# A change to a kernel

A Trainium2 kernel in raw Bass. Each change is traced through the code before it is run; then its result is given, and at the end why.

## The inputs

From the reference program:

~~~python
D_MODEL = 2048
BATCH = 1
SEQ = 256
DEPTH = 1
CHUNK = 64
D_MIX = D_MODEL
D_LRU = D_MIX // 2
N_LRU_HEADS = 8
LRU_HEAD_DIM = D_LRU // N_LRU_HEADS
D_SC = D_MIX - D_LRU
N_SC_GROUPS = 16
SC_GROUP_DIM = D_SC // N_SC_GROUPS
LRU_CONV_W = 4
SC_CONV_W = 3
RG_C = 8.0
D_FF = 5632
EPS = 1e-6
D_IN = 2 * D_LRU + 3 * D_SC
kernel_name = "hybrid_rglru_shortconv_macaron_block"
_drawn_inputs = setup_inputs
def setup_inputs(seed: int = 0) -> dict:
    key = jax.random.key(seed)
    ks = jax.random.split(key, 32)
    f32 = jnp.float32
    def nrm(k, shape, fan_in):
        return jax.random.normal(k, shape, f32) * (fan_in ** -0.5)
    def gain(k, shape):
        return 1.0 + 0.05 * jax.random.normal(k, shape, f32)
    L = DEPTH
    u = jax.random.uniform(ks[20], (L, D_LRU), f32, 0.9, 0.999)
    a0 = u ** (1.0 / RG_C)
    lam = jnp.log(a0) - jnp.log1p(-a0)
    return {
        "x": jax.random.normal(ks[0], (BATCH, SEQ, D_MODEL), f32),
        "ffn1_pre_g": gain(ks[1], (L, D_MODEL)),
        "ffn1_w_gate": nrm(ks[2], (L, D_MODEL, D_FF), D_MODEL),
        "ffn1_w_up": nrm(ks[3], (L, D_MODEL, D_FF), D_MODEL),
        "ffn1_w_down": nrm(ks[4], (L, D_FF, D_MODEL), D_FF),
        "ffn1_post_g": gain(ks[5], (L, D_MODEL)),
        "mix_pre_g": gain(ks[6], (L, D_MODEL)),
        "w_in": nrm(ks[7], (L, D_MODEL, D_IN), D_MODEL),
        "lru_conv_w": nrm(ks[8], (L, LRU_CONV_W, D_LRU), LRU_CONV_W),
        "lru_conv_b": 0.01 * jax.random.normal(ks[9], (L, D_LRU), f32),
        "lru_w_r": nrm(ks[10], (L, N_LRU_HEADS, LRU_HEAD_DIM, LRU_HEAD_DIM), LRU_HEAD_DIM),
        "lru_b_r": 0.01 * jax.random.normal(ks[11], (L, N_LRU_HEADS, LRU_HEAD_DIM), f32),
        "lru_w_i": nrm(ks[12], (L, N_LRU_HEADS, LRU_HEAD_DIM, LRU_HEAD_DIM), LRU_HEAD_DIM),
        "lru_b_i": 0.01 * jax.random.normal(ks[13], (L, N_LRU_HEADS, LRU_HEAD_DIM), f32),
        "lru_lambda": lam,
        "sc_conv_w": nrm(ks[14], (L, SC_CONV_W, D_SC), SC_CONV_W),
        "w_out": nrm(ks[15], (L, D_MIX, D_MODEL), D_MIX),
        "mix_post_g": gain(ks[16], (L, D_MODEL)),
        "ffn2_pre_g": gain(ks[17], (L, D_MODEL)),
        "ffn2_w_gate": nrm(ks[18], (L, D_MODEL, D_FF), D_MODEL),
        "ffn2_w_up": nrm(ks[19], (L, D_MODEL, D_FF), D_MODEL),
        "ffn2_w_down": nrm(ks[21], (L, D_FF, D_MODEL), D_FF),
        "ffn2_post_g": gain(ks[22], (L, D_MODEL)),
    }
def setup_inputs(seed=0):
    import zlib
    import numpy as np
    out = dict(_drawn_inputs(seed))
    spreads = {}
    factors = {'lru_conv_b': 3.309, 'lru_b_r': 64.0, 'lru_b_i': 52.549, 'ffn2_post_g': 3.577}
    for name, (base, spread) in spreads.items():
        noise = np.random.default_rng([zlib.crc32(name.encode()), seed]).standard_normal(out[name].shape)
        drawn = base * np.exp(spread * noise) if base else spread * noise
        out[name] = __import__('jax').numpy.asarray(drawn.astype(out[name].dtype))
    for name, factor in factors.items():
        out[name] = (out[name] * factor).astype(out[name].dtype)
    return out
~~~

## The kernel

This version passes the check below. Parts that the changes do not touch are left out, as marked.

~~~python
import concourse.bass as bass
from concourse import mybir
from contextlib import ExitStack
import math
P = 128
TOK = 2
W = 512
GK = 2
SLOTS = 4
EPS = 1e-6
def hybrid_block_kernel(nc, x, f1_pre, f1_wg, f1_wu, f1_wd, f1_post, mix_pre, w_in, conv_w, conv_b,
                        w_r, b_r, w_i, b_i, lam, sc_w, w_out, mix_post, f2_pre, f2_wg, f2_wu, f2_wd,
# ... lines 13 to 37 left out
    before, uses, last_use, count = [], [], [None] * SLOTS, [0] * SLOTS
# ... lines 39 to 108 left out
    with ctx:
# ... lines 110 to 218 left out
        def bank(n, width=W, start=0):
# ... lines 220 to 278 left out
        unit_hi, unit_lo = sem("unit_hi"), sem("unit_lo")
        unit_used = sem("unit_used")
        sums_done = sem("sums_done")
        t_hi_done, t_lo_done = sem("t_hi_done"), sem("t_lo_done")
        bank_done = sem("bank_done")
        m1_out = sem("m1_out")
        evac = sem("evac")
        act_ready = sem("act_ready")
        pair_hid = sem("pair_hid")
        hT_out = sem("hT_out")
        x32_done = sem("x32_done")
        form_sum, form_hi, form_lo = sem("form_sum"), sem("form_hi"), sem("form_lo")
        resid_kept, resid_back = sem("resid_kept"), sem("resid_back")
        d_full = [sem(f"d_full{n}") for n in range(4)]
        d_hi_done, d_lo_done, d_used = sem("d_hi_done"), sem("d_lo_done"), sem("d_used")
        d_sums = sem("d_sums")
        d_b12 = [sem(f"d_b12_{n}") for n in range(2)]
        d_pair = [sem(f"d_pair{n}") for n in range(2)]
        d_u1 = sem("d_u1")
        dsum_hi_done, dsum_lo_done = sem("dsum_hi_done"), sem("dsum_lo_done")
        d_form, d_form_hi, d_form_lo = sem("d_form"), sem("d_form_hi"), sem("d_form_lo")
        n1_done, n1_out = sem("n1_done"), sem("n1_out")
        n6_done, n7_done = sem("n6_done"), sem("n7_done")
        rest_ready = sem("rest_ready")
        rest_added = sem("rest_added")
        kept_out = sem("kept_out")
        pair_done = sem("pair_done")
        def seven(q, p):
            return p in SEVEN[q[1]]
        def d_loaded(f, p):
            loads = [32 if g in DS else 16 for g in range(p % 4, NU, 4)]
            return f * sum(loads) + sum(loads[:p // 4 + 1])
        def pair_sem(f, g):
            return (ds_count(f, g) - 1) % 2
        def d_pair_sum(f, g):
            n = (ND - NF_D) * f + DS.index(g)
            return d_pair[n % 2], 16 * (n // 2 + 1)
        def u1_by_dve(f, g):
            return g >= GF and g in DS
        def u1_count(f, g):
            return NF_D * f + DS.index(g) - (ND - NF_D) + 1
        def d_pairs(f, g):
            return 16 * ((ds_count(f, g) - 1) // 2 + 1)
        def d_count(f, p):
            return NU * f + p + 1
        def ds_count(f, p):
            return ND * f + DS.index(p) + 1
        def unit_count(f, q, p):
            return lin(q, GP, UNITS * f + p + 1)
        def turns(q, a, b):
            it, c = q
            return b if isinstance(it, int) else it * a + b
        def seven_place(q, p):
            return first_seven[q[1]] + SEVEN[q[1]].index(p)
        def seven_count(f, q, p):
            return turns(q, turn_sevens, NS * f + seven_place(q, p) + 1)
        def sums_count(f, q, p, back=0):
            return turns(q, 2 * turn_sevens, 2 * (NS * f + seven_place(q, p) + 1) - back)
        def seven_sem(q, p):
            return seven_place(q, p) % 2
        def pair_count(f, q, p):
            units = [p in SEVEN[c] for c in range(HALVES)]
            return turns(q, 16 * sum(units[1:1 + TURN]), 16 * (sum(units) * f + sum(units[:q[1] + 1])))
        def raw_loads(c, p):
            return [32 if r in SEVEN[c] else 16 for r in range(p % 4, p + 1, 4)]
        def raw_count(f, q, p):
            halves = [sum(raw_loads(c, p % 4 + 4)) for c in range(HALVES)]
            return turns(q, sum(halves[1:1 + TURN]),
                         sum(halves) * f + sum(halves[:q[1]]) + sum(raw_loads(q[1], p)))
        def two_back(f, q, p):
            n = seven_place(q, p) - 2
            c = max(c for c in range(HALVES) if first_seven[c] <= n)
            return unit_count(f, (q[0], c), SEVEN[c][n - first_seven[c]])
        BLOCKS = [(0, 0), (0, 1), (1, 0), (1, 1), (0, 2), (0, 3), (1, 2), (1, 3)]
        NBLK = len(BLOCKS)
        CONV_W, CONV_B, B_R, B_I, LAM, SC_W = (
            3 * KD + HEADS * n for n in (0, TAPS_A, TAPS_A + 1, TAPS_A + 2, TAPS_A + 3, TAPS_A + 4))
        HI_FIRST = ("split:0 hi:0 split:1 hi:1 split:2 split:3 hi:2 hi:3 split:4 hi:4 split:5 hi:5 "
                    "split:6 split:7 hi:6 hi:7")
        LO_FIRST = HI_FIRST.replace("hi", "lo")
# ... lines 359 to 367 stand in the diff
        Z = [(kind, jc) for kinds in (("gate", "lru"), ("c", "x", "b")) for jc in range(JC) for kind in kinds]
        Z_COL = {kind: n * DL for n, kind in enumerate(("lru", "gate", "b", "c", "x"))}
        NZ = len(Z)
        Z_SCALE = {(q + 1, 3 if q else 5): q for q in range(NZ)}
        Z_TAKE = {(q + 2, 0): q for q in range(NZ - 1)}
        del Z_TAKE[8, 0]
        Z_TAKE[8, 3] = 6
        Z_TAKE[NZ, 5] = NZ - 1
        Y_PART = {(6, 6): 0, (8, 0): 1, (8, 5): 2, (NZ, 5): 3}
        block = ctx.enter_context(nc.Block())
        @block.sync
        def _(sync):
            def load(pl, j, src):
                s = pl.slot(j)
                if not pl.first(j):
                    sync.wait_ge(lo_ready, pl.freed(j))
                sync.dma_start(raw[:, s], src).then_inc(raw_full[s], 16)
            def load_gain(g, first=0, end=D):
                sync.dma_start(gpost[:, first:end], g[:, first:end].broadcast_to([P, end - first])).then_inc(gpost_in, 16)
            def load_small_b():
                row = 0
                for a, n in ((mix_pre[0].rearrange("(k p) -> k p", p=P), KD), (f2_pre[0].rearrange("(k p) -> k p", p=P), KD)):
                    sync.dma_start(small_b[row:row + n, :], a).then_inc(small_b_in, 16)
                    row += n
                for a, n in ((conv_w[0].rearrange("t (k p) -> (t k) p", p=P), TAPS_A),
                             (conv_b[0].rearrange("(k p) -> k p", p=P), 1), (b_r[0], 1), (b_i[0], 1),
                             (lam[0].rearrange("(k p) -> k p", p=P), 1),
                             (sc_w[0].rearrange("t (k p) -> (t k) p", p=P), TAPS_B)):
                    sync.dma_start(small_b[row:row + n * HEADS, :], a).then_inc(small_b_in, 16)
                    row += n * HEADS
            def load_chunk(pl, w, c, js):
                for j in js:
                    load(pl, j, w[:, GK * j:GK * j + GK, columns(c)])
            def ffn(f):
                up, down = starts[f"up{f + 1}"], starts[f"down{f + 1}"]
                w_gate, w_up, w_down = ffn_w[f]
                for j in range(GP):
                    load_chunk(Place(up), w_gate, 0, [j])
                    for k in (X_LOADS[j] if f == 0 else ()):
                        t, c = BLOCKS[k]
                        sync.dma_start(resid[:, t, columns(c)], x_v[:, t, columns(c)]).then_inc(x_in[k], 16)
                if f == 0:
                    load_small_b()
                for j in range(GP):
                    load_chunk(Place(up + GP), w_up, 0, [j])
                    if f == 1 and j == 3:
                        sync.wait_ge(resid_new, 2 * NBLK)
                        sync.dma_start(keep, resid[:]).then_inc(resid_kept, 16)
                load_half(f, w_gate, (0, 0))
                with sync.Fori(0, (HALVES - 2) // TURN) as it:
                    for c in range(1, 1 + TURN):
                        load_half(f, (w_gate, w_up)[c % 2], (it, c))
                load_half(f, w_up, (0, HALVES - 1))
                for g in range(NU):
                    if g < 4:
                        sync.wait_ge(unit_used, unit_count(f, (0, HALVES - 1), 4 + g))
                    else:
                        sync.wait_ge(d_used, d_count(f, g - 4))
                    if g == DS[ND - NF_D - 1] + 4:
                        load_gain((f1_post, f2_post)[f], 0, 2 * W)
                    first = 2 * W * (g // GF)
                    k, b = GK * KK[g], d_raw[d_place(g)]
                    if g in DS:
                        sync.dma_start(b[:, B12], w_down[:, k + 1, first + W:first + 2 * W]
                                       ).then_inc(d_b12[pair_sem(f, g)], 16)
                        sync.dma_start(b[:, B21:B22 + 1].rearrange("p n c -> p (n c)"),
                                       w_down[:, k, first:first + 2 * W]).then_inc(d_full[g % 4], 16)
                        sync.dma_start(b[:, B11], w_down[:, k + 1, first:first + W]).then_inc(d_full[g % 4], 16)
                    else:
                        sync.dma_start(b.rearrange("p (k n) c -> p k (n c)", k=GK),
                                       w_down[:, k:k + GK, first:first + 2 * W]).then_inc(d_full[g % 4], 16)
                pl = Place(down)
                for j in range(2 * SLOTS):
                    if j < SLOTS:
                        if j % 2 == 0:
                            sync.wait_ge(d_used, d_count(f, NU - 4 + j // 2))
                        sync.dma_start(raw[:, pl.slot(j)], w_down[:, GK * j:GK * j + GK, columns(2)]
                                       ).then_inc(raw_full[pl.slot(j)], 16)
                    else:
                        load(pl, j, w_down[:, GK * (j - SLOTS):GK * (j - SLOTS) + GK, columns(3)])
# ... lines 448 to 507 left out
        def _(pool):
# ... lines 509 to 514 left out
            def splits(r):
                pl = Place(starts[PHASE[r]])
                for j in POOL_SPLITS[r]:
# ... lines 518 to 577 left out
        def _(act):
# ... lines 579 to 583 left out
            def split(pl, j):
# ... lines 585 to 628 left out
            def hand_over(r):
                pl = Place(starts[PHASE[r]])
                act.wait_ge(cst_ready, min(r, 1) + 1)
                for what, n in order(HI_FIRST if r == 0 else HI):
                    if what == "split":
                        split(pl, n)
# ... lines 635 to 656 left out
            def first_chunks(f):
                pl = Place(starts[f"up{f + 1}"])
                for j in range(GP, 2 * GP):
# ... lines 660 to 664 left out
                    split(pl, j)
# ... lines 666 to 742 left out
            def summed_chunks(g0, n_groups, hook):
                with act.Fori(0, NC - 1) as it:
                    pl = Place(g0 + n_groups, it, n_groups)
                    for j in range(n_groups):
# ... lines 747 to 750 left out
                        split(pl, j)
            def ffn(f):
# ... lines 753 to 801 left out
                for j in range(SLOTS):
                    split(last, j)
                first_sum_out(f, 1)
                for j in range(SLOTS, 2 * SLOTS):
                    split(last, j)
# ... lines 807 to 903 left out
            for q in range(1, NZ):
                for j in range(GP):
                    mixer_steps(q, j)
                    split(Place(starts["in"] + GP * q), j)
            for j in range(GP):
                mixer_steps(NZ, j)
                split(Place(starts["out"]), j)
# ... lines 911 to 915 left out
        def _(dve):
# ... lines 917 to 922 left out
            def split(pl, j):
# ... lines 924 to 940 left out
            def update(d, n, t, c):
# ... lines 942 to 960 left out
            def hand_over(r):
                pl = Place(starts[PHASE[r]])
                for what, n in order((LO_FIRST, LO, LO)[r]):
                    if what == "split":
                        if n - 1 in POOL_SPLITS[r]:
                            dve.wait_ge(lo_ready, pl.count(n - 1))
                        split(pl, n)
                    elif what == "lo":
# ... lines 969 to 975 left out
                    else:
                        update(r - 1, n, *BLOCKS[n])
# ... lines 978 to 1021 left out
            def first_chunks(f):
                pl = Place(starts[f"up{f + 1}"])
                for j in range(GP, 2 * GP):
# ... lines 1025 to 1028 left out
                    split(pl, j)
# ... lines 1030 to 1120 left out
            def summed_chunks(d, g0, n_groups, hook):
                with dve.Fori(0, NC - 1) as it:
                    for j in range(n_groups):
# ... lines 1124 to 1126 left out
                        split(Place(g0 + n_groups, it, n_groups), j)
            def ffn(f):
# ... lines 1129 to 1190 left out
                for j in range(SLOTS):
                    split(last, j)
# ... lines 1193 to 1195 left out
                for j in range(SLOTS, 2 * SLOTS):
                    split(last, j)
# ... lines 1198 to 1399 left out
            for q in range(1, NZ):
                for j in range(GP):
                    mixer_steps(q, j)
                    split(Place(starts["in"] + GP * q), j)
            for j in range(GP):
                mixer_steps(NZ, j)
                split(Place(starts["out"]), j)
# ... lines 1407 to 1410 left out
            for t in range(TOK):
                gain_bank(2, NC - 1, t)
                post_norm(2, t)
                for c in range(NC):
                    update(2, NC * t + c, t, c)
        @block.tensor
        def _(pe):
            te = nc.tensor
            def products(pl, j, hi, lo, kt, t, dst, start, stop, onto=False):
                s = pl.slot(j)
                for k in range(GK):
                    xh, xl = hi[:, kt + k, part(t)], lo[:, kt + k, part(t)]
# ... lines 1423 to 1427 left out
            def group(pl, j, hi, lo, jk, n_groups, banks):
                pe.wait_ge(lo_ready, pl.count(j))
                for t in range(TOK):
                    last = products(pl, j, hi, lo, GK * jk, t, banks[t], jk == 0, jk == n_groups - 1)
                last.then_inc(w_used, 1)
            def last_groups(pl, j0, hi, lo, n_groups, banks, at_group=None, r=None):
                for t in range(TOK):
                    for j in range(j0, n_groups):
# ... lines 1436 to 1441 left out
                        last = products(pl, j, hi, lo, GK * j, t, banks[t], j == 0, j == n_groups - 1)
# ... lines 1443 to 1511 left out
            def three(dst, xs, hi, lo, start, stop):
                te.matmul(dst, xs[0], hi, start=start, stop=False)
                te.matmul(dst, xs[0], lo, start=False, stop=False)
# ... lines 1515 to 1766 left out
~~~

## The check

Each version is built for the chip and then run in the instruction-level simulator with its race detector on. The run must end, and the outputs must be finite and agree with the reference within bounds. A version can fail by a data race, a semaphore race, a deadlock, NaN or inf, wrong values, a read of memory that it has not written, or a refusal by the build. The simulator fills memory that was never written with NaN and refuses most reads of bytes that still belong to an earlier tile.

## Change 1, to the kernel above

~~~diff
--- before.py
+++ after.py
@@ -359,9 +359,9 @@
         HI = ("square:0 split:0 hi:0 split:1 split:2 square:1 hi:1 split:3 hi:2 hi:3 split:4 hi:4 "
               "split:5 hi:5 split:6 split:7 hi:6 hi:7")
         LO = ("part:0 part:1 post:0 update:0 update:1 split:0 lo:0 split:1 post:1 split:2 update:2 lo:1 update:3 "
-              "lo:2 update:4 lo:3 bank:0 update:5 split:4 lo:4 bank:1 update:6 lo:5 split:6 "
+              "split:3 lo:2 update:4 lo:3 bank:0 update:5 split:4 lo:4 bank:1 split:5 update:6 lo:5 split:6 "
               "update:7 split:7 lo:6 lo:7")
-        POOL_SPLITS = ((), (3, 5), (3, 5))
+        POOL_SPLITS = ((), (), ())
         def order(steps):
             return [(what, int(n)) for what, n in (step.split(":") for step in steps.split())]
         PHASE = ("up1", "in", "up2")
~~~

### Trace

1. The diff has two hunks of effect. `LO` gains `split:3` before `lo:2` and `split:5` between `bank:1` and `update:6`. `POOL_SPLITS` goes from `((), (3, 5), (3, 5))` to `((), (), ())`. Touched: the split of raw chunks 3 and 5 in hand-overs r=1 ("in") and r=2 ("up2"), the engine that runs them, and the semaphore `lo_ready` (plus whatever the split reads and writes: `raw[:, s]` and the hi/lo weight slots). No shape, bank or tag changes.

2. Who ran splits 3 and 5 before? Old `LO` has on the vector engine split:0, 1, 2, 4, 6, 7; pool's `splits(r)` runs `for j in POOL_SPLITS[r]`, that is 3 and 5. Together 0..7, each once. New `LO`, read in order: split:0, split:1, split:2, split:3, split:4, split:5, split:6, split:7. Each chunk once, ascending, all on the vector engine. With an empty tuple pool's loop body runs zero times. No chunk is split twice or missed.

3. Does `lo_ready` keep its count? The loader waits `lo_ready, pl.freed(j)` and the tensor engine waits `lo_ready, pl.count(j)`. Before, increments came from the vector engine's `split` and pool's loop, in sequence. The old line `if n - 1 in POOL_SPLITS[r]: dve.wait_ge(lo_ready, pl.count(n - 1))` held split 4 until pool's 3 and split 6 until pool's 5, so the count rose in order. With one producer the branch is never taken, and splits 3 then 4 come in one engine's program order. If each split adds one, chunks 0..7 still add eight. Pool's increment is in an unprinted line, but the shared `pl.count(n - 1)` wait requires that it reached the same count.

4. Same-engine ordering: could split 4's increment land ahead of split 3's? Both sit on the vector queue, which the Trainium skill's PSUM page calls strict FIFO, and r=0 already runs eight splits consecutively by `LO_FIRST = HI_FIRST.replace("hi", "lo")` with `POOL_SPLITS[0] = ()`. The same `split` body at r=0 therefore carries chunks 3 and 5 on this engine, with the same slots when `Place` maps j to four slots. The body's own waits are left out.

5. What waits did pool's loop carry that now vanish? Its body is unprinted; it must need raw loaded, the hi part from the scalar engine, and the weight slot freed by `w_used`. The vector `split` needs the same inputs for every other chunk: 0, 1, 2, 4, 6, 7 cover all slots 0..3 (4 to slot 0, 6 to slot 2, 7 to slot 3, 1 to slot 1). So its waits are general over slots.

6. Is there any wait on a pool-specific semaphore? The scalar side's `split(pl, j)` for `HI` still runs 0..7: HI has split:0, 1, 2, 3, 4, 5, 6, 7. If a lo split waits on a cumulative hi count, `pl.count`-style numbers do not depend on the lo engine. Whether a separate pool counter or scratch buffer exists elsewhere cannot be seen in the printed lines.

7. Deadlock by position: does split:3 at its new place wait on something later on the vector queue? Chunk 3 uses slot 3, whose previous holder belongs to the prior phase (the down or out chunks), already finished by the tensor engine before the sums that `update:2` and `update:3` consume. Its raw load waits `lo_ready` at `pl.freed(3)`, a count reached by the preceding phase's split. Nothing there needs lo:2.

8. Split:5 uses slot 1, freed when the tensor engine has consumed chunk 1. In the old order split:4 needs slot 0 likewise, and came after lo:3, with bank:0 and update:5 before it; split:6 came after lo:5. Now split:5 precedes update:6 and lo:5. Does consuming chunk 1 need lo:5 or update:6? Chunk j contracts k-tiles GK*j, GK*j+1: 2 and 3 for chunk 1. With D=2048 there are 16 k-tiles, and eight hi/lo pieces over BLOCKS, ordered (0,0),(0,1),(1,0),(1,1),...: columns 0..1 of both tokens are blocks 0..3, which cover k-tiles 0..7, so chunks 0..3. lo:0..lo:3 all precede split:5.

9. Does split:6 on slot 2 (chunk 2, k-tiles 4, 5, blocks 1 and 3) stay satisfied? Yes, by lo:3. Split:7 on slot 3 by the same blocks. The old split:6 already waited for split 5's count, so split 5 was already required before split:6, with lo:5 independent of it; the scalar side has split:5 before hi:6 also, and runs hi:5 after split 5, so hi:5 follows scalar split:5 without needing lo:5.

10. Could the scalar engine's split 5 depend on vector work after the new place? In `HI`, "split:4 hi:4 split:5 hi:5": hi:4 needs update:4, ahead of split:5 in `LO`. Scalar split 5 does not need update:6. No cycle appears.

11. Weighing: the riskiest new access is split:5's write to slot 1; lo:0..lo:3 precede it, so consuming chunk 1 needs nothing later in `LO`, and the wait for `w_used` is in the scalar engine's split, which the vector split follows. The hidden pool waits leave a small residue. The forecast is a pass, with any failure likeliest as a hang or a missing pool-side wait.

Verdict before the run: it passes the check (chance of passing: 88 in 100).

### Result

The version passed the check. It also gave the right result on a Trainium2 chip.

## Why change 1 passed

A near version deadlocked:

~~~text
DeadlockException: Deadlock detected!
simulate(): machine quiescent with 27 timeline(s) still parked — deadlock:
  core 0 I-10309: parked on SemWait { wait: SyncWait { sync_type: semaphore, id: 105, ant_name: Some("lo_ready"), wait_mode: sem_ge_imm, wait_value: Some(28), wait_reg: None }, receive_overhead_ns: 12 }
  core 0 I-1834: parked on SemWait { wait: SyncWait { sync_type: semaphore, id: 137, ant_name: Some("mean_pre"), wait_mode: sem_ge_imm, wait_value: Some(2), wait_reg: None }, receive_overhead_ns: 35 }
[cut]
~~~

From that version to this one:

~~~diff
--- before.py
+++ after.py
@@ -360,5 +360,5 @@
               "split:5 hi:5 split:6 split:7 hi:6 hi:7")
         LO = ("part:0 part:1 post:0 update:0 update:1 split:0 lo:0 split:1 post:1 split:2 update:2 lo:1 update:3 "
-              "lo:2 update:4 lo:3 bank:0 update:5 split:4 lo:4 bank:1 update:6 lo:5 split:6 "
+              "split:3 lo:2 update:4 lo:3 bank:0 update:5 split:4 lo:4 bank:1 split:5 update:6 lo:5 split:6 "
               "update:7 split:7 lo:6 lo:7")
         POOL_SPLITS = ((), (), ())
~~~

Pool's loop is `for j in POOL_SPLITS[r]`, so with `((), (), ())` it splits nothing in the two later hand-overs, and chunks 3 and 5 need another engine. The new `LO` carries `split:3` and `split:5`, so the vector engine's `hand_over` splits 0 to 7 once each, in ascending order. That keeps every `pl.count(j)` on `lo_ready` reachable.

The two places also fit: `lo:0` to `lo:3` precede `split:5`, and the order of splits and `lo` steps is that of `LO_FIRST`, which runs without pool's splits, except that `LO` has `split:2` before `lo:1`. The wait under `if n - 1 in POOL_SPLITS[r]` is no longer emitted, but it only ordered two producers, and one is left.

The near version has the empty tuples and the old `LO`, without those two steps. Nobody then does the split of chunks 3 and 5 that pool did (the scalar engine's own `split:3` and `split:5` in `HI` remain), and `lo_ready` falls short by two in such a hand-over if each split adds one, as step 3 assumes. Its message shows a wait for `lo_ready` at 28 parked; the two versions differ only in the `LO` line. Which chunk 28 stands for, and whether the parked `mean_pre` wait is only a consequence, the printed lines do not tell; the latter is likely. The deciding rule, every awaited increment needs a producer, comes from the code and the message. The chip run also gave the right result.

The trace in hindsight. Step 2 decided it: each chunk once, on one engine. Step 1's "two hunks of effect" is wrong: the diff has one hunk, with two changed lines. Step 4's "runs eight splits consecutively" is wrong: `LO_FIRST` interleaves them with `lo` steps, as in "split:0 lo:0 split:1 lo:1". The point drawn stands, since `POOL_SPLITS[0]` was already empty. Steps 5 and 6 rested on the left-out split bodies, step 7 on unprinted earlier phases, and steps 8 to 10 on the unprinted consumers and scalar body. The result settles the doubt of step 6 about a counter or buffer of pool's own, and the hang feared in steps 7 to 10.

To carry over. When work on chunks moves from one engine's list to another's, check that both lists together still name each chunk once, in the order that the shared counting semaphore assumes, and that the new place comes after whatever frees the chunk's slot.
